# A change to a kernel

A Trainium2 kernel in raw Bass. Each change is traced through the code before it is run; then its result is given, and at the end why.

## The inputs

From the reference program:

~~~python
D_MODEL = 2048
BATCH = 1
SEQ = 256
DEPTH = 1
POOL_WINDOWS = (2, 4, 8, 16)
POOL_GROUPS = 4
POOL_WIDTH = D_MODEL // 2
POOL_GROUP_DIM = POOL_WIDTH // POOL_GROUPS
GLA_HEADS = 4
GLA_KEY_DIM = D_MODEL // 2
GLA_VALUE_DIM = D_MODEL
GLA_HEAD_K = GLA_KEY_DIM // GLA_HEADS
GLA_HEAD_V = GLA_VALUE_DIM // GLA_HEADS
GLA_GATE_RANK = 16
GLA_GATE_TAU = 16.0
GLA_CHUNK = 64
D_FF = -(-8 * D_MODEL // (3 * 256)) * 256
N_BRANCHES = 2
EPS = 1e-6
IN_SIZES = (POOL_WIDTH, GLA_KEY_DIM, GLA_KEY_DIM, GLA_VALUE_DIM, GLA_GATE_RANK, GLA_VALUE_DIM, N_BRANCHES * D_MODEL)
D_IN = sum(IN_SIZES)
DEPTH_2 = 2
MEM_TOKENS = 256
ROPE_THETA = 10000.0
Q_BLOCK = 128
MLA_HEADS = D_MODEL // 256
QK_NOPE_DIM = 128
QK_ROPE_DIM = 64
QK_HEAD_DIM = QK_NOPE_DIM + QK_ROPE_DIM
V_HEAD_DIM = 128
Q_LORA_RANK = D_MODEL // 4
KV_LORA_RANK = D_MODEL // 8
MLA_WIDTH = MLA_HEADS * V_HEAD_DIM
CONV_WIDTH = D_MODEL // 4
CONV_K = 3
MEM_HEADS = 4
MEM_HEAD_DIM = D_MODEL // 16
def setup_inputs(seed=0):
    out = dict(first_inputs(seed))
    for name, value in second_inputs(seed + 1).items():
        if name != "x":
            out[name + "_2"] = value
    return out
def setup_inputs(seed=0):
    import zlib
    import numpy as np
    out = dict(_drawn_inputs(seed))
    spreads = {}
    factors = {'b_branch_gates': 8.0,
     'q_norm_g_2': 8.0,
     'kv_norm_g_2': 8.0,
     'mem_norm_g_2': 8.0,
     'post_norm_g_2': 3.627}
    for name, (base, spread) in spreads.items():
        noise = np.random.default_rng([zlib.crc32(name.encode()), seed]).standard_normal(out[name].shape)
        drawn = base * np.exp(spread * noise) if base else spread * noise
        out[name] = __import__('jax').numpy.asarray(drawn.astype(out[name].dtype))
    for name, factor in factors.items():
        out[name] = (out[name] * factor).astype(out[name].dtype)
    return out
~~~

## The kernel

This version passes the check below. Parts that the changes do not touch are left out, as marked.

~~~python
from contextlib import ExitStack
import numpy as np
import concourse.bass as bass
from concourse import mybir
F32 = mybir.dt.float32
F32R = mybir.dt.float32r
I32 = mybir.dt.int32
ACT = mybir.ActivationFunctionType
ALU = mybir.AluOpType
AX = mybir.AxisListType
T = 256
DM = 2048
KD = DM // 128
# ... lines 14 to 22 stand in the diff
for _n, _w in (("mix_pre", 16), ("ffn_pre", 16), ("pre0", 16), ("pre1", 16), ("mem0", 16), ("mem1", 16),
               ("q0", 4), ("q1", 4), ("kv0", 2), ("kv1", 2), ("gla", 4), ("pool", 8), ("conv0", 12), ("conv1", 12)):
    GAINS[_n] = (_at, _w)
    _at += _w
G_END = _at
def shape_constants():
    c = np.zeros((128, C_END), np.float32)
    c[:, C_ID:C_ID + 128] = np.eye(128, dtype=np.float32)
    for l, m in enumerate(LEVELS):
# ... lines 32 to 44 stand in the diff
    for g, w in enumerate((2, 4, 8, 16)):
        for t in range(256):
            lo = max(t + 1 - w, 0)
            pm[lo:t + 1, g, t] = 1.0 / (t + 1 - lo)
            pm[t, g, t] -= 1.0
    pool = pm.astype(np.float32).reshape(2, 128, 1024).transpose(1, 0, 2).reshape(128, 2048)
    return c, np.ascontiguousarray(pool)
class Queues:
    def __init__(self, nc, ctx):
        self.nc, self.ctx = nc, ctx
        self.engines = {"sync": nc.sync, "gpsimd": nc.gpsimd, "scalar": nc.scalar, "vector": nc.vector,
                        "tensor": nc.tensor}
# ... lines 57 to 63 left out
    def put(self, engine, stage, fn, waits, by=1):
        sem = self.sem(stage)
        need = {}
        for w in waits:
            if w is not None:
                need[w[0]] = max(need.get(w[0], 0), w[1])
        for name, value in need.items():
            if self.waited[engine].get(name, 0) < value:
# ... lines 72 to 76 left out
    def pe(self, fn, *waits, stage="pe_bg"):
        return self.put("tensor", stage, fn, waits)
    def dve(self, fn, *waits, stage="dve_bg"):
        return self.put("vector", stage, fn, waits)
    def act(self, fn, *waits, stage="act_bg"):
        return self.put("scalar", stage, fn, waits)
    def pool(self, fn, *waits, stage="pool"):
        return self.put("gpsimd", stage, fn, waits)
    def dma(self, stage, out, in_, *waits):
        return self.put("sync", stage, lambda e: e.dma_start(out, in_), waits, by=16)
class Halves:
    def __init__(self, h, l):
        self.h, self.l, self.ready, self.read = h, l, {}, None
# ... lines 90 to 92 left out
        self.n = sum(w for _, w in cols)
        self.renews = ()
def turns(n):
    for _ in range(n):
        yield
def build(nc, a, cst, cpool, gains, out):
    with ExitStack() as ctx:
        q = Queues(nc, ctx)
        base = 1152
        def at(name, shape, off, dt=F32):
            return nc.alloc_sbuf_tensor_at(name, shape, dt, offset=base + int(off * 1024))
        ident = at("ident", [128, 128], 0)
# ... lines 105 to 113 stand in the diff
        RA, RB, RC = 68, 100, 132
        def halves(name, nk, off_h, off_l):
            return Halves(at(name + "h", [128, nk, T], off_h, F32R), at(name + "l", [128, nk, T], off_l, F32R))
        pm = [ctx.enter_context(nc.psum_tensor(f"pm{i}", [128, 2, 512], F32)) for i in range(2)]
        pb = {i: ctx.enter_context(nc.psum_tensor(f"pb{i}", [128, 512], F32)) for i in (4, 5, 6, 7)}
        pm_free = [(), ()]
        bank_free = {4: (), 5: (), 6: (), 7: ()}
        busy = set()
        done = {}
        def acquire(*banks):
            for b in banks:
                if b not in busy:
                    busy.add(b)
                    return b
            return None
        def release(b, *tokens):
            bank_free[b] = tokens
            busy.discard(b)
# ... lines 132 to 136 left out
        def spawn(g):
            gens.append(g)
# ... lines 139 to 144 left out
        def until(cond):
            n = 0
            while not cond():
                assert gens and n < 20000, "nothing left to wait for"
# ... lines 149 to 153 left out
        t_c = [q.dma("d_c0", ident[:, :], cst[:, C_ID:C_ID + 128])]
        def split(ps_view, dst, kt0, n, gname, gi, toks):
            if gname is None:
                h = q.act(lambda e: e.activation(dst.h[:, kt0:kt0 + n, :], ps_view, ACT.Copy), *toks, stage="act_h")
                return q.dve(lambda e: e.tensor_tensor(dst.l[:, kt0:kt0 + n, :], ps_view,
                                                       dst.h[:, kt0:kt0 + n, :].bitcast(F32), ALU.subtract),
                             h, stage="dve_l")
            for j in range(n):
                h = q.act(lambda e, j=j: e.activation(dst.h[:, kt0 + j, :], ps_view[:, j, :], ACT.Copy,
                                                      scale=gcol(gname, gi + j)), *toks, t_gain, stage="act_h")
            for j in range(n):
                l = q.dve(lambda e, j=j: e.scalar_tensor_tensor(
                    dst.l[:, kt0 + j, :], ps_view[:, j, :], gcol(gname, gi + j),
                    dst.h[:, kt0 + j, :].bitcast(F32), ALU.mult, ALU.subtract), h, t_gain, stage="dve_l")
            return l
        def transposes(src, toks, nft, dst, kt0, gname=None, gi=0, free=(), after=None, lead=2):
            pending = None
            yield from turns(lead)
            def evacuate(p):
                b, i, n, t = p
                view = pb[b][:, 0:n * T].rearrange("p (n t) -> p n t", t=T)
                l = split(view, dst, kt0 + i, n, gname, gi + i, (t, *free))
                release(b, l)
                for j in range(n):
                    dst.ready[kt0 + i + j] = l
            for i in range(0, nft, 2):
                n = min(2, nft - i)
                while (b := acquire(6, 7)) is None:
                    if pending:
                        evacuate(pending)
                        pending = None
                    yield
                def run(e, i=i, n=n, b=b):
                    for j in range(n):
                        for half in range(2):
                            o = j * T + half * 128
                            ins = e.transpose(pb[b][:, o:o + 128], src(i + j, half), ident[:, :])
                    return ins
                t = q.pe(run, t_c[0], *bank_free[b], *toks(i), *(toks(i + 1) if n == 2 else ()), stage="pe_t")
                if pending:
                    evacuate(pending)
                pending = (b, i, n, t)
                if after is not None:
                    after(t)
                yield
            evacuate(pending)
        def copy_transposed(src, toks, nft, dst, put, free=(), after=None):
            yield from turns(2)
            for i in range(0, nft, 2):
                n = min(2, nft - i)
                while (b := acquire(6, 7)) is None:
                    yield
                def run(e, i=i, n=n, b=b):
                    for j in range(n):
                        for half in range(2):
                            o = j * T + half * 128
                            ins = e.transpose(pb[b][:, o:o + 128], src(i + j, half), ident[:, :])
                    return ins
                t = q.pe(run, t_c[0], *bank_free[b], *toks, stage="pe_t")
                yield
                view = pb[b][:, 0:n * T].rearrange("p (n t) -> p n t", t=T)
                c = q.act(lambda e, i=i, n=n, view=view: e.activation(dst(i, n), view, ACT.Copy), t, *free)
                release(b, c)
# ... lines 217 to 219 left out
        def rstd(parts, n, toks, into):
            width = parts[1]
            s = parts[0]
            if n > 1:
                r = stat(2)
                t = q.dve(lambda e: e.tensor_reduce(r, s.rearrange("p (h c) -> p h c", h=2), AX.X, ALU.add), *toks)
# ... lines 226 to 229 left out
            t = q.dve(lambda e: e.tensor_scalar(v, s2, 1.0 / width, EPS, ALU.mult, ALU.add), *toks)
            return q.pool(lambda e: e.tensor_tensor(into, v, neg_half, ALU.pow), t, t_nh)
        junk_t = [None]
        def squares(src, ssout, *toks):
            n = 1
            for d in src.shape[1:]:
                n *= d
            junk_t[0] = q.act(lambda e: e.activation(junk[:, 0:n], src, ACT.Square, accum_out=ssout),
                              *toks, junk_t[0])
            return junk_t[0]
# ... lines 240 to 242 left out
        def load(j):
# ... lines 244 to 247 left out
            for ap, w in g.cols:
                loads[j] = q.dma(f"d_w{j % NRAW}", r[:, :, o:o + w],
                                 ap[kts[0] * 128:(kts[-1] + 1) * 128, :].rearrange("(k p) n -> p k n", p=128), free)
                o += w
        def emit_split(j):
# ... lines 253 to 256 left out
            if g.gain is None:
                th = q.act(lambda e: e.activation(h[:, 0:n], r[:, 0:n], ACT.Copy), loads[j], free, stage="act_w")
                tl = q.dve(lambda e: e.tensor_tensor(l[:, 0:n], r[:, 0:n], h[:, 0:n].bitcast(F32), ALU.subtract),
                           th, stage="dve_w")
            else:
                for i, k in enumerate(kts):
                    s = slice(i * g.n, (i + 1) * g.n)
                    th = q.act(lambda e, s=s, k=k: e.activation(h[:, s], r[:, s], ACT.Copy, scale=gcol(g.gain, k)),
                               loads[j], free, t_gain, stage="act_w")
                for i, k in enumerate(kts):
                    s = slice(i * g.n, (i + 1) * g.n)
                    tl = q.dve(lambda e, s=s, k=k: e.scalar_tensor_tensor(
                        l[:, s], r[:, s], gcol(g.gain, k), h[:, s].bitcast(F32), ALU.mult, ALU.subtract),
                        th, t_gain, stage="dve_w")
            split_done.append(tl)
            if j + NRAW < len(slabs):
                load(j + NRAW)
        def stream(groups):
            for g in groups:
                for i in range(0, len(g.kts), g.per):
                    slabs.append((g, g.kts[i:i + g.per]))
# ... lines 278 to 284 left out
            for g in groups:
                until(lambda: pm_free[pair] is not None)
                acc, free = pm[pair], pm_free[pair]
                pm_free[pair] = None
                first, last = g.kts[0], g.kts[-1]
                for i in range(0, len(g.kts), g.per):
# ... lines 291 to 294 left out
                    for m, k in enumerate(kts):
                        until(lambda: k in g.act.ready)
                        def run(e, k=k, m=m, h=h, l=l):
                            s = slice(m * g.n, (m + 1) * g.n)
                            for half in range(2):
                                t = slice(half * 128, half * 128 + 128)
# ... lines 301 to 303 left out
                                ins = e.matmul(o, g.act.l[:, k, t], h[:, s], start=False, stop=(k == last))
                            return ins
                        tok = q.pe(run, split_done[n], g.act.ready[k], *free, stage="pe_w")
                        free = ()
                        pump()
                    pe_done.append(tok)
                    n += 1
                g.act.read = tok
                for act in g.renews:
                    act.ready.clear()
# ... lines 314 to 324 left out
        t_x = [q.dma(f"d_xc{c}", X0[:, :, c * 512:(c + 1) * 512], x_in[:, :, c * 512:(c + 1) * 512]) for c in range(4)]
        t_gain = q.dma("d_g", gain[:, :], gains)
        neg_half = stat(2)
        t_nh = q.pool(lambda e: e.memset(neg_half, -0.5))
# ... lines 329 to 331 left out
        def start():
# ... lines 333 to 335 left out
            for i, _ in enumerate(g):
                if i < 8:
                    half, c = i // 4, i % 4
                    toks.append(squares(X0[:, half, c * 512:(c + 1) * 512], ss1[:, half * 4 + c:half * 4 + c + 1], t_x[c]))
# ... lines 340 to 345 left out
        p_tm = at("p_tm", [128, 2, 1024], RB)
        dT = at("dT", [128, 8, T], RB + 16)
        poolM = at("poolM", [128, 2, 4, T], RC + 16)
        wpool = at("wpool", [128, 8, T], RC + 24)
        paT = halves("paT", 8, RC + 32, RC + 40)
        def fin_p(c):
            def fin(acc, tok, free_now):
# ... lines 353 to 355 left out
                for half in range(2):
                    t = q.act(lambda e, half=half: e.activation(
                        p_tm[:, half, c * 512:(c + 1) * 512], acc[:, half, :], ACT.Copy, scale=rs1[:, half:half + 1]),
                        tok, done["rs1"])
                free_now(t)
                yield from turns(2)
                for i in range(2):
                    ft0 = 4 * c + 2 * i
                    while (b := acquire(4, 5)) is None:
                        yield
                    def run(e, ft0=ft0, b=b):
                        for j in range(2):
                            for h in range(2):
                                ins = e.matmul(pb[b][:, j * T:(j + 1) * T], p_tm[:, h, (ft0 + j) * 128:(ft0 + j + 1) * 128],
                                               poolM[:, h, ft0 // 2, :], start=(h == 0), stop=(h == 1))
                        return ins
                    t1 = q.pe(run, t, done["pm"], *bank_free[b])
                    yield
                    t2 = q.dve(lambda e, ft0=ft0, b=b: e.tensor_copy(
                        dT[:, ft0:ft0 + 2, :], pb[b][:, :].rearrange("p (n t) -> p n t", t=T)), t1)
                    def run2(e, ft0=ft0, b=b):
                        for j in range(2):
                            for h in range(2):
                                ins = e.matmul(pb[b][:, j * T:(j + 1) * T], wpool[:, ft0 + h, j * 128:(j + 1) * 128],
                                               dT[:, ft0 + h, :], start=(h == 0), stop=(h == 1))
                        return ins
                    yield from turns(2)
                    t3 = q.pe(run2, t2, done["wp"])
                    yield
                    l = split(pb[b][:, :].rearrange("p (n t) -> p n t", t=T), paT, ft0, 2, "pool", ft0, (t3,))
                    release(b, l)
                    paT.ready[ft0] = paT.ready[ft0 + 1] = l
                    done["pool_pe"] = t3
                    done["pool_dve"] = l
# ... lines 390 to 395 stand in the diff
        glrT = at("glrT", [32, T], 218.5)
        def constants():
            done["pm"] = q.dma("d_pm", poolM[:, :, :, :].rearrange("p a g t -> p (a g t)"), cpool)
            yield from turns(4)
            done["wp"] = q.dma("d_wp", wpool[:, :, :], a["w_pool"][0].rearrange("g (c p) d -> p (g c) d", p=128))
            yield from turns(4)
# ... lines 402 to 410 stand in the diff
            while "rs1" not in done:
                yield
            for half in range(2):
                t = q.act(lambda e, half=half: e.activation(glr[:, half, :], acc[:, half, 0:16], ACT.Copy,
                                                            scale=rs1[:, half:half + 1]), tok, done["rs1"])
            free_now(t)
            yield from turns(2)
            while (b := acquire(6, 7)) is None:
                yield
            def run(e):
                for half in range(2):
                    ins = e.transpose(pb[b][0:16, half * 128:half * 128 + 128], glr[:, half, :], ident[:, :])
                return ins
            t = q.pe(run, t, t_c[0], *bank_free[b], stage="pe_t")
            yield
            t = q.dve(lambda e: e.tensor_copy(glrT[0:16, :], pb[b][0:16, 0:T]), t, t_one)
            release(b, t)
            yield from turns(2)
            tl = []
            for i in range(4):
                half, c = i // 2, i % 2
                while (b := acquire(4, 5)) is None:
                    yield
                t1 = q.pe(lambda e, half=half, c=c, b=b: e.matmul(
                    pb[b][:, :], glrT[0:17, half * 128:half * 128 + 128], wgu[:, c * 512:(c + 1) * 512],
                    start=True, stop=True), t, done["wgu"], *bank_free[b])
                yield
                lo = la[:, half, c * 512:(c + 1) * 512]
                t2 = q.dve(lambda e, lo=lo, b=b: e.tensor_scalar(lo, pb[b][:, :], 0.0, None, ALU.min), t1)
                tm = latmp[:, i, :]
                t3 = q.dve(lambda e, lo=lo, tm=tm, b=b: e.scalar_tensor_tensor(tm, lo, -2.0, pb[b][:, :],
                                                                               ALU.mult, ALU.add), t2)
                release(b, t3)
                yield
                t4 = q.act(lambda e, tm=tm: e.activation(tm, tm, ACT.Exp, scale=-1.0), t3)
                tl.append((lo, tm, t2, t4))
            yield
            ends = []
            for lo, tm, t2, t4 in tl:
# ... lines 450 to 458 stand in the diff
        oTp = [halves(f"oT{h}", 4, RC + 8 * h, RC + 8 * h + 4) for h in range(4)]
        class Heads:
            read = None
            ready = {}
            class part:
                def __init__(self, which):
                    self.which = which
                def __getitem__(self, i):
                    p, k, t = i
                    return (oTp[k // 4].h if self.which == "h" else oTp[k // 4].l)[p, k % 4, t]
            h, l = part("h"), part("l")
        oT = Heads()
        oT.ready = {}
        STG = [at(f"stg{i}", [128, 2, 512], 180 + 4 * i) for i in range(2)]
# ... lines 473 to 486 stand in the diff
                if ring4_free[i] is not None:
                    f = ring4_free[i]
                    ring4_free[i] = None
                    return i, f
            return None
        def fin_qk(h):
            def fin(acc, tok, free_now):
                while done["head"] < h - 2 or (s := take4()) is None:
                    yield
                i, f = s
                S = ring4[i]
                for half in range(2):
# ... lines 499 to 506 stand in the diff
                    hin[h, "q" if ft < 2 else "k"] = c
# ... lines 508 to 514 stand in the diff
                for half in range(2):
                    t = q.act(lambda e, half=half: e.activation(HV[h][:, half, :], acc[:, half, :], ACT.Copy,
                                                                scale=rs1[:, half:half + 1]), tok, done["rs1"],
                              done["x0T"], done["x0sq"], done["pool_pe"])
                free_now(t)
                hin[h, "v"] = t
                yield
                spawn(head(h))
            return fin
        rsil = {}
        def fin_r(h):
            def fin(acc, tok, free_now):
                while (s := take4()) is None:
                    yield
                i, f = s
                for half in range(2):
                    t = q.act(lambda e, half=half: e.activation(ring4[i][:, half, :], acc[:, half, :], ACT.Silu,
                                                                scale=rs1[:, half:half + 1]), tok, *f)
                free_now(t)
                rsil[h] = (i, t)
                yield
# ... lines 536 to 542 stand in the diff
            busy.update((4, 5))
# ... lines 544 to 681 stand in the diff
            if h == 3:
                done["gla_end"] = to
            oT_h = oTp[h]
            oT_h.ready = {}
            lastt = []
            yield from transposes(lambda ft, half: R[:, half, ft * 128:(ft + 1) * 128], lambda ft: on, 4, oT_h, 0,
                                  "gla", 0, free=(to,), after=lastt.append)
            ring4_free[ri] = (lastt[-1],)
            for k in range(4):
                oT.ready[h * 4 + k] = oT_h.ready[k]
            done["oT", h] = True
        mixT = halves("mixT", 16, RB, RB + 16)
# ... lines 694 to 698 left out
        def fin_gate(c, br):
            i = bi_n[0] % 2
            bi_n[0] += 1
            def fin(acc, tok, free_now):
                bt = q.dma(f"d_bi{i}", BI[i][:, :], b_br[br:br + 1, c * 512:(c + 1) * 512].broadcast_to([128, 512]),
                           bi_free[i])
                while (s := take4()) is None:
# ... lines 706 to 708 left out
                for half in range(2):
                    t = q.dve(lambda e, half=half: e.scalar_tensor_tensor(
                        G[:, half, :], acc[:, half, :], rs1[:, half:half + 1], BI[i][:, :], ALU.mult, ALU.add), tok, bt, *f)
# ... lines 712 to 718 left out
        def fin_branch(c, br):
            def fin(acc, tok, free_now):
# ... lines 721 to 724 left out
                t = q.dve(lambda e: e.tensor_tensor(G[:, :, :], acc[:, :, :], G[:, :, :], ALU.mult), tok, tg)
# ... lines 726 to 732 left out
                t = q.dve(lambda e: e.tensor_tensor(G0[:, :, :], G0[:, :, :], G[:, :, :], ALU.add), t, done["ga", c])
                ring4_free[r] = (t,)
                lastt = []
                yield
                yield from transposes(lambda ft, half: G0[:, half, ft * 128:(ft + 1) * 128], lambda ft: (t,), 4, mixT,
                                      4 * c, free=(done["gla_end"],), after=lastt.append)
                ring4_free[r0] = (lastt[-1],)
                done["mix", c] = lastt[-1]
            return fin
        X = at("X", [128, 2, DM], RC)
# ... lines 743 to 746 left out
        mkT = [at(f"mkT{l}", [128, 4, T], 200 + 8 * l) for l in range(2)]
        mv = [at(f"mv{l}", [128, 2, 512], 204 + 8 * l) for l in range(2)]
        x2T = halves("x2T", 16, RB, RB + 16)
        def fin_out(c, WOt, BCt, bct, ssq, tag, prior=()):
            def fin(acc, tok, free_now):
# ... lines 752 to 754 left out
                for half in range(2):
                    w.append(squares(acc[:, half, :], ssq[:, half * 4 + c:half * 4 + c + 1], tok))
                cs = slice(c * 512, (c + 1) * 512)
                for half in range(2):
                    t = q.dve(lambda e, half=half: e.tensor_tensor(WOt[:, half, cs], acc[:, half, :], BCt[:, cs], ALU.mult),
# ... lines 760 to 764 left out
        def residual(tag, WOt, Xt, ssq, xt, dstT, gname, sq_next, rs_next, free, out_dma=False):
            while any((tag, c) not in done for c in range(4)) or (tag == "wo1" and "X" not in done):
# ... lines 767 to 771 left out
            def add(c):
                cs = slice(c * 512, (c + 1) * 512)
                for half in range(2):
                    txs[c, half] = q.dve(lambda e, half=half: e.scalar_tensor_tensor(
                        Xt[:, half, cs], WOt[:, half, cs], r[:, half:half + 1], Xt[:, half, cs], ALU.mult, ALU.add),
                        tr, done[tag, c][0], xt())
            if out_dma:
                o = out.rearrange("b (h p) d -> p (b h) d", p=128)
                for c in range(4):
                    add(c)
                    for half in range(2):
                        done["out"] = q.dma("d_out", o[:, half, c * 512:(c + 1) * 512],
# ... lines 784 to 786 left out
            add(0)
            for c in range(4):
                if c < 3:
                    add(c + 1)
                yield from transposes(lambda ft, half: Xt[:, half, (4 * c + ft) * 128:(4 * c + ft + 1) * 128],
                                      lambda ft: (txs[c, 0], txs[c, 1]), 4, dstT, 4 * c, gname, 4 * c, free=free(),
                                      after=lastt.append, lead=0)
                for half in range(2):
                    sq.append(squares(Xt[:, half, c * 512:(c + 1) * 512],
# ... lines 796 to 799 left out
        def bcast(name, dst, src, *w):
            done[name] = q.dma("d_bc", dst[:, :], src.broadcast_to([128, DM]), *w)
        def reload_x(w):
            for c in range(4):
                yield from turns(3)
                t = q.dma("d_x", X[:, :, c * 512:(c + 1) * 512], x_in[:, :, c * 512:(c + 1) * 512], *w)
            done["X"] = t
        def mem_prep():
            while ("mix", 3) not in done:
                yield
            yield from turns(8)
# ... lines 811 to 813 left out
            tm = []
            for c in range(4):
                yield from turns(3)
                tm.append(q.dma(f"d_m{c}", MEM[:, :, c * 512:(c + 1) * 512], m_in[:, :, c * 512:(c + 1) * 512], *w))
# ... lines 818 to 821 left out
            for _ in transposes(lambda ft, half: MEM[:, half, ft * 128:(ft + 1) * 128], lambda ft: (tm[ft // 4],), 16, memT, 0,
                                free=(hT.read,), lead=2):
                if i < 8:
                    half, c = i // 4, i % 4
                    sq.append(squares(MEM[:, half, c * 512:(c + 1) * 512], ssm[:, half * 4 + c:half * 4 + c + 1], tm[c]))
# ... lines 827 to 830 left out
        MST = [at(f"mst{i}", [128, 2, 512], 188 + 4 * i) for i in range(2)]
        def fin_mk(l):
            def fin(acc, tok, free_now):
                while "rsm" not in done:
                    yield
                S = MST[l]
                for half in range(2):
                    t = q.act(lambda e, half=half: e.activation(S[:, half, :], acc[:, half, :], ACT.Copy,
                                                                scale=rsm[:, half:half + 1]), tok, done["rsm"])
# ... lines 840 to 842 left out
                yield from copy_transposed(lambda ft, half: S[:, half, ft * 128:(ft + 1) * 128], (t,), 4,
                                           lambda i, n: mkT[l][:, i:i + n, :], put)
            return fin
        def fin_mv(l):
            def fin(acc, tok, free_now):
                while "rsm" not in done:
                    yield
                for half in range(2):
                    t = q.act(lambda e, half=half: e.activation(mv[l][:, half, :], acc[:, half, :], ACT.Copy,
                                                                scale=rsm[:, half:half + 1]), tok, done["rsm"])
# ... lines 853 to 857 left out
        FST = [at(f"fst{i}", [128, 2, 512], RC + 32 + 4 * i) for i in range(2)]
# ... lines 859 to 863 left out
        def take2(free_list):
            for i in range(len(free_list)):
                if free_list[i] is not None:
# ... lines 867 to 871 left out
        def fin_fgate(c):
            def fin(acc, tok, free_now):
                while (s := take2(fst_free)) is None or ("rs", "wo1") not in done:
                    yield
                i, f = s
                for half in range(2):
                    t = q.act(lambda e, half=half: e.activation(FST[i][:, half, :], acc[:, half, :], ACT.Silu,
                                                                scale=rs2[:, half:half + 1]), tok, done["rs", "wo1"], *f)
# ... lines 880 to 883 left out
        def fin_fup(c, part, kt0):
            def fin(acc, tok, free_now):
# ... lines 886 to 888 left out
                S = FST[i]
                for half in range(2):
                    t = q.dve(lambda e, half=half: e.scalar_tensor_tensor(
                        S[:, half, :], acc[:, half, :], rs2[:, half:half + 1], S[:, half, :], ALU.mult, ALU.mult), tok, tg)
# ... lines 893 to 903 left out
        def fin_down(part, c):
            def fin(acc, tok, free_now):
                cs = slice(c * 512, (c + 1) * 512)
# ... lines 907 to 950 left out
        def rope_tables():
# ... lines 952 to 989 left out
            ts = t
# ... lines 991 to 999 left out
        def rope(src, dst, heads, toks, free):
# ... lines 1001 to 1008 left out
            t1 = q.dve(lambda e: e.tensor_tensor(v[1], x2, sb_, ALU.mult))
            q.dve(lambda e: e.tensor_tensor(v[2], x2, cb, ALU.mult))
            t2 = q.dve(lambda e: e.tensor_tensor(v[3], x1, sb_, ALU.mult))
# ... lines 1012 to 1017 left out
        def layer(l):
# ... lines 1019 to 1035 left out
            def fin_ql(acc, tok, free_now):
# ... lines 1037 to 1039 left out
                S = S2[i]
                for half in range(2):
                    t = q.act(lambda e, half=half: e.activation(S[:, half, :], acc[:, half, :], ACT.Copy,
                                                                scale=rs[:, half:half + 1]), tok, rs_tok(), *f, *prior())
# ... lines 1044 to 1051 left out
            def fin_kv(acc, tok, free_now):
# ... lines 1053 to 1055 left out
                S = S2[i]
                for half in range(2):
                    t = q.act(lambda e, half=half: e.activation(S[:, half, 0:320], acc[:, half, 0:320], ACT.Copy,
                                                                scale=rs[:, half:half + 1]), tok, rs_tok(), *f, *prior())
# ... lines 1060 to 1107 left out
            def attend(lane, scores, keys, v, scale, gate_ap, gate_key, kt, extra):
# ... lines 1109 to 1112 left out
                P, PT = Pt[lane], PTt[lane]
# ... lines 1114 to 1367 left out
        def G(act, w, c0, n, fin, kts=k16, per=2, gain=None):
            return Group(act, [(w[:, c0:c0 + n], n)], kts, per, fin, gain)
        groups = [G(hT, w_in, o_p + 512 * c, 512, fin_p(c)) for c in range(2)]
        groups.append(G(hT, w_in, o_g, 16, fin_g, per=16))
# ... lines 1372 to 1476 left out
~~~

## The check

Each version is built for the chip and then run in the instruction-level simulator with its race detector on. The run must end, and the outputs must be finite and agree with the reference within bounds. A version can fail by a data race, a semaphore race, a deadlock, NaN or inf, wrong values, a read of memory that it has not written, or a refusal by the build. The simulator fills memory that was never written with NaN and refuses most reads of bytes that still belong to an earlier tile.

## Change 1, to the kernel above

~~~diff
--- before.py
+++ after.py
@@ -14,9 +14,9 @@
 DFF = 5632
 EPS = 1e-6
 NRAW, NSPLIT, AHEAD = 6, 4, 3
-LEVELS = (32, 16, 8, 4, 2, 1)
+LEVELS = (64, 32, 16, 8, 4, 2, 1)
 TWO_PI = 6.283185307179586
-C_ID, C_M, C_MASK, C_DEC, C_INV = 0, 128, 128 + 896, 128 + 2 * 896, 256 + 2 * 896
+C_ID, C_M, C_MASK, C_INV = 0, 128, 128 + 1536, 128 + 1536 + 448
 C_END = C_INV + 32
 GAINS = {}
 _at = 0
@@ -32,13 +32,14 @@
         for i in range(128):
             ref = (i // (2 * m)) * 2 * m + m - 1
             lo, hi = (ref + 1, i) if i > ref else (i + 1, ref)
-            c[lo:hi + 1, C_M + l * 128 + i] = 1.0 / 16.0
+            for o in ((l,) if l < 4 else (l, l + 4)):
+                c[lo:hi + 1, C_M + o * 128 + i] = 1.0 / 16.0
             if i <= ref:
-                c[i, C_MASK + l * 128 + ref + 1:C_MASK + l * 128 + ref + 1 + m] = 1.0 / 16.0
+                o = C_MASK + l * 64 + (i // (2 * m)) * m
+                c[i, o:o + m] = 1.0 / 16.0
     for i in range(128):
-        c[(i // 64) * 64:i + 1, C_M + 6 * 128 + i] = 1.0 / 16.0
-        c[i, C_MASK + 6 * 128 + i] = 1.0 / 16.0
-        c[i + 1:(i // 64) * 64 + 64, C_DEC + i] = 1.0 / 16.0
+        c[i + 1:, C_M + 7 * 128 + i] = 1.0 / 16.0
+        c[:i + 1, C_M + 11 * 128 + i] = 1.0 / 16.0
     inv = 1.0 / (np.float32(10000.0) ** (np.arange(0, 64, 2, dtype=np.float32) / np.float32(64)))
     c[:, C_INV:C_INV + 32] = inv.astype(np.float32)
     pm = np.zeros((256, 4, 256), np.float64)
@@ -105,9 +106,9 @@
         gain = at("gain", [128, G_END], 0.5)
         st = at("st", [128, 256], 1.5)
         junk = at("junk", [128, 512], 2.5)
-        cM = at("cM", [128, 896], 4.5)
-        cMask = at("cMask", [128, 7, 128], 8)
-        cDec = at("cDec", [128, 128], 11.5)
+        cM = at("cM", [128, 1536], 208.5, F32R)
+        cM0 = at("cM0", [128, 1536], 188)
+        cMask = at("cMask", [128, 448], 4.5)
         raw = [at(f"raw{i}", [128, 1024], 12 + 4 * i) for i in range(NRAW)]
         wh = [at(f"wh{i}", [128, 1024], 36 + 4 * i, F32R) for i in range(NSPLIT)]
         wl = [at(f"wl{i}", [128, 1024], 52 + 4 * i, F32R) for i in range(NSPLIT)]
@@ -390,6 +391,8 @@
                     yield
             return fin
         la = at("la", [128, 2, 1024], RB + 8)
+        laH = at("laH", [128, 2, 1024], RB, F32R)
+        laL = at("laL", [128, 2, 1024], RB + 8, F32R)
         latmp = at("latmp", [128, 4, 512], RB + 24)
         wgu = at("wgu", [17, 1024], 214.5)
         glr = at("glr", [128, 2, 16], 219.5)
@@ -402,9 +405,10 @@
             q.dma("d_wgu", wgu[0:16, :], a["w_gate_up"][0])
             done["wgu"] = q.dma("d_wgu", wgu[16:17, :], a["b_gate"])
             yield
-            q.dma("d_cm", cM[:, :], cst[:, C_M:C_M + 896])
-            q.dma("d_cm", cMask[:, :, :].rearrange("p a b -> p (a b)"), cst[:, C_MASK:C_MASK + 896])
-            done["cM"] = q.dma("d_cm", cDec[:, :], cst[:, C_DEC:C_DEC + 128])
+            q.dma("d_cm", cM0[:, :], cst[:, C_M:C_M + 1536])
+            t = q.dma("d_cm", cMask[:, :], cst[:, C_MASK:C_MASK + 448])
+            yield from turns(4)
+            done["cM"] = q.dve(lambda e: e.tensor_copy(cM[:, :], cM0[:, :]), t)
         late_loads.append(constants)
         t_one = q.dve(lambda e: e.memset(glrT[:, :], 1.0))
         def fin_g(acc, tok, free_now):
@@ -450,9 +454,15 @@
                 t5 = q.act(lambda e, tm=tm: e.activation(tm, tm, ACT.Ln, bias=1.0), t4)
                 ends.append((lo, tm, t2, t5))
             yield
-            for lo, tm, t2, t5 in ends:
+            while 7 not in paT.ready:
+                yield
+            for i, (lo, tm, t2, t5) in enumerate(ends):
+                half, cs = i // 2, slice((i % 2) * 512, (i % 2) * 512 + 512)
                 t6 = q.dve(lambda e, lo=lo, tm=tm: e.tensor_tensor(lo, lo, tm, ALU.subtract), t2, t5)
-            done["la"] = t6
+                t7 = q.act(lambda e: e.activation(laH[:, half, cs], lo, ACT.Copy), t6, done["pool_pe"])
+                t8 = q.dve(lambda e: e.tensor_tensor(laL[:, half, cs], lo, laH[:, half, cs].bitcast(F32), ALU.subtract), t7)
+                yield
+            done["la"] = t8
         HV = [at(f"hv{h}", [128, 2, 512], RC + 8 * h) for h in range(4)]
         HQ = [at(f"hq{h}", [128, 2, T], RC + 8 * h + 4) for h in range(4)]
         HK = [at(f"hk{h}", [128, 2, T], RC + 8 * h + 6) for h in range(4)]
@@ -473,14 +483,9 @@
         G2 = [at(f"g2{i}", [128, 2, 512], 200.5 + 4 * i) for i in range(2)]
         ring4 = [STG[0], STG[1], G2[0], G2[1]]
         ring4_free = [(), (), (), ()]
-        Sst = at("Sst", [128, 2, 512], 188)
-        AT = at("AT", [128, 2, 128], 192)
-        TMP = at("TMP", [128, 7, 128], 193)
-        ktm = [at(f"ktm{i}", [128, 2, T], 208.5 + 2 * i) for i in range(2)]
-        kexp = at("kexp", [128, 2, T], 212.5)
-        E = at("E", [128, 2, 7, T], RB + 16)
-        eg = at("eg", [128, 2, 4], 220)
-        ktm_free = [None, None]
+        TMP = at("TMP", [128, 2, 448], 188)
+        AT = at("AT", [128, 3, 128], 192)
+        E = at("E", [128, 2, 8, T], RB + 16)
         hin = {}
         def take4():
             for i in range(4):
@@ -499,8 +504,6 @@
                     t = q.act(lambda e, half=half: e.activation(S[:, half, :], acc[:, half, :], ACT.Copy,
                                                                 scale=rs1[:, half:half + 1]), tok, done["rs1"], *f)
                 free_now(t)
-                tk = q.dve(lambda e: e.tensor_copy(ktm[h % 2][:, :, :], S[:, :, 256:512]), t, ktm_free[h % 2])
-                hin[h, "ktm"] = tk
                 w = (done["x0T"], done["x0sq"], done["pool_pe"])
                 last = []
                 def put(ft, c, tr):
@@ -508,7 +511,7 @@
                     last.append(tr)
                 yield from copy_transposed(lambda ft, half: S[:, half, ft * 128:(ft + 1) * 128], (t,), 4,
                                            lambda i, n: (HQ if i == 0 else HK)[h][:, :, :], put, free=w)
-                ring4_free[s[0]] = (tk, last[-1])
+                ring4_free[s[0]] = (last[-1],)
             return fin
         def fin_v(h):
             def fin(acc, tok, free_now):
@@ -536,7 +539,7 @@
             return fin
         done["head"] = -1
         done["e_free"] = ()
-        done["S_free"] = None
+        done["at_free"] = None
         def head(h):
             while done["head"] != h - 1 or "la" not in done or (4 in busy) or (5 in busy):
                 yield
@@ -544,138 +547,109 @@
             Q, K, V = HQ[h], HK[h], HV[h]
             fr = {4: bank_free[4], 5: bank_free[5]}
             lat = done["la"]
-            te = []
             pending = None
-            def decay_exp(b, ft, half, lo, n, t1):
+            def decay_exp(b, ft, half, lo, t1):
                 ts = slice(half * 128, half * 128 + 128)
-                t = q.act(lambda e: e.activation(E[:, ft, lo:lo + n, ts],
-                                                 pb[b][:, 0:n * 128].rearrange("p (l t) -> p l t", l=n), ACT.Exp),
+                t = q.act(lambda e: e.activation(E[:, ft, lo:lo + 4, ts],
+                                                 pb[b][:, :].rearrange("p (l t) -> p l t", l=4), ACT.Exp),
                           t1, *done["e_free"])
                 fr[b] = (t,)
                 return t
             for ft in range(2):
                 for half in range(2):
                     c0 = h * 256 + ft * 128
-                    for b, lo, n in ((4, 0, 4), (5, 4, 3)):
-                        t1 = q.pe(lambda e: e.matmul(pb[b][:, 0:n * 128], la[:, half, c0:c0 + 128],
-                                                     cM[:, lo * 128:(lo + n) * 128], start=True, stop=True),
-                                  lat, done["cM"], *fr[b])
+                    for b, lo, o in ((4, 0, 0), (5, 4, 512 + 512 * half)):
+                        def sums(e):
+                            e.matmul(pb[b][:, :], laH[:, half, c0:c0 + 128], cM[:, o:o + 512], start=True, stop=False)
+                            return e.matmul(pb[b][:, :], laL[:, half, c0:c0 + 128], cM[:, o:o + 512], start=False, stop=True)
+                        t1 = q.pe(sums, lat, done["cM"], *fr[b])
                         if pending:
-                            te = (decay_exp(*pending),)
-                        pending = (b, ft, half, lo, n, t1)
+                            decay_exp(*pending)
+                        pending = (b, ft, half, lo, t1)
                         yield
-            te = (decay_exp(*pending),)
+            te = decay_exp(*pending)
             yield
-            def dec(e):
-                for half in range(2):
-                    ins = e.matmul(pb[4][:, half * T:half * T + T], cDec[:, :], la[:, half, h * 256:h * 256 + 256],
-                                   start=True, stop=True)
-                return ins
-            t1 = q.pe(dec, *fr[4])
-            done["la_read"] = t1
-            xt = []
-            for l, m in enumerate(LEVELS):
+            for l, m in enumerate((*LEVELS, 128)):
                 v = E[:, :, l, :].rearrange("p f (b s m) -> p f b s m", s=2, m=m)
                 for s, src, key in ((0, K, "k"), (1, Q, "q")):
                     sv = src[:, :, :].rearrange("p f (b s m) -> p f b s m", s=2, m=m)
                     for f in range(2):
                         tx = q.dve(lambda e, v=v, sv=sv, s=s, f=f: e.tensor_tensor(
-                            v[:, f, :, s, :], v[:, f, :, s, :], sv[:, f, :, s, :], ALU.mult), *te, hin[h, key])
+                            v[:, f, :, s, :], v[:, f, :, s, :], sv[:, f, :, s, :], ALU.mult), te, hin[h, key])
                 if l % 2 == 1:
                     yield
-            ge = E[:, :, 6, :].rearrange("p f (c t) -> p f c t", c=4)
-            t5 = q.dve(lambda e: e.tensor_copy(eg[:, :, :], ge[:, :, :, 63]), *te, done["S_free"])
-            qe = E[:, :, 6, :]
-            t6 = q.dve(lambda e: e.scalar_tensor_tensor(qe, Q[:, :, :], 1.0 / 16.0, qe, ALU.mult, ALU.mult), t5)
-            t2 = q.act(lambda e: e.activation(kexp[:, :, :], pb[4][:, :].rearrange("p (h f) -> p h f", h=2), ACT.Exp),
-                       t1, hin.get("kexp"))
-            kd = ktm[h % 2]
-            tk = q.dve(lambda e: e.tensor_tensor(kd[:, :, :], kd[:, :, :], kexp[:, :, :], ALU.mult), t2, hin[h, "ktm"])
-            hin["kexp"] = tk
-            fr = {4: (t2,), 5: fr[5]}
+            yield from turns(2)
+            while (b2 := acquire(6, 7)) is None:
+                yield
+            def levels(e, half, b):
+                ts = slice(half * 128, half * 128 + 128)
+                for l, m in enumerate(LEVELS):
+                    for ft in range(2):
+                        rhs = E[:, ft, l, ts].rearrange("p (b s m) -> p b s m", s=2, m=m)[:, :, 1, :]
+                        ins = e.matmul(pb[b][:, l * 64:l * 64 + 64], E[:, ft, l, ts], rhs, start=(ft == 0), stop=(ft == 1))
+                return ins
+            def blocks(e):
+                for half in range(2):
+                    ts = slice(half * 128, half * 128 + 128)
+                    for ft in range(2):
+                        e.matmul(pb[b2][:, ts], K[:, ft, ts], Q[:, ft, ts], start=(ft == 0), stop=(ft == 1))
+                for ft in range(2):
+                    ins = e.matmul(pb[b2][:, 256:384], E[:, ft, 7, 0:128], E[:, ft, 7, 128:256], start=(ft == 0),
+                                   stop=(ft == 1))
+                return ins
+            tb = q.pe(blocks, hin[h, "k"], hin[h, "q"], tx, *bank_free[b2])
+            tl = [q.pe(lambda e: levels(e, half, 4 + half), tx, *fr[4 + half]) for half in range(2)]
             yield
+            tc = q.act(lambda e: e.activation(AT[:, 2, :], pb[b2][:, 256:384], ACT.Copy, scale=1.0 / 16.0), tb,
+                       done["at_free"])
+            ta = []
             for half in range(2):
-                ts = slice(half * 128, half * 128 + 128)
-                def prod(e, b, ls):
-                    for n, l in enumerate(ls):
-                        for ft in range(2):
-                            lhs = E[:, ft, l, ts] if l < 6 else K[:, ft, ts]
-                            rhs = E[:, ft, l, ts] if l < 6 else Q[:, ft, ts]
-                            ins = e.matmul(pb[b][:, n * 128:n * 128 + 128], lhs, rhs, start=(ft == 0), stop=(ft == 1))
-                    return ins
-                t1 = q.pe(lambda e: prod(e, 4, range(0, 4)), t6, *fr[4])
-                t2 = q.pe(lambda e: prod(e, 5, range(4, 7)), *fr[5])
-                yield
-                t3 = q.dve(lambda e: e.tensor_tensor(TMP[:, 0:4, :], pb[4][:, :].rearrange("p (l t) -> p l t", l=4),
-                                                     cMask[:, 0:4, :], ALU.mult), t1, done.get("tmp"))
-                t4 = q.dve(lambda e: e.tensor_tensor(TMP[:, 4:7, :], pb[5][:, 0:384].rearrange("p (l t) -> p l t", l=3),
-                                                     cMask[:, 4:7, :], ALU.mult), t2)
-                fr = {4: (t3,), 5: (t4,)}
-                ta = q.dve(lambda e, half=half: e.tensor_reduce(AT[:, half, :], TMP[:, :, :].rearrange("p l t -> p t l"),
-                                                                AX.X, ALU.add), t3, t4, done["S_free"])
-                done["tmp"] = ta
-                yield
-            ts_ = None
+                ta.append(q.dve(lambda e: e.scalar_tensor_tensor(
+                    AT[:, half, :], pb[b2][:, half * 128:half * 128 + 128], 1.0 / 16.0, ident[:, :], ALU.mult, ALU.mult),
+                    tb, t_c[0], done["at_free"]))
+            release(b2, tc, ta[1])
+            tm = []
+            for half in range(2):
+                tm.append(q.dve(lambda e: e.tensor_tensor(TMP[:, half, :], pb[4 + half][:, 0:448], cMask[:, :], ALU.mult),
+                                tl[half], done["cM"], done.get("tmp")))
+                fr[4 + half] = (tm[half],)
+            for l, m in enumerate(LEVELS):
+                for half in range(2):
+                    v = AT[:, half, :].rearrange("p (b s m) -> p b s m", s=2, m=m)[:, :, 1, :]
+                    ta[half] = q.dve(lambda e: e.tensor_tensor(
+                        v, v, TMP[:, half, l * 64:l * 64 + 64].rearrange("p (b m) -> p b m", m=m), ALU.add),
+                        ta[half], tm[half])
+                if l % 3 == 2:
+                    yield
+            done["tmp"] = ta[1]
+            yield from turns(2)
             osq = stat(2)
             ors = stat(2)
             on = []
-            last_s_read = None
             while h not in rsil:
                 yield
             ri, rt = rsil[h]
             R = ring4[ri]
-            for half in range(2):
-                tsl = slice(half * 128, half * 128 + 128)
-                to = q.pe(lambda e, half=half: e.matmul(pb[4][:, :], AT[:, half, :], V[:, half, :], start=True, stop=False,
-                                                        skip_group_check=True), ta, hin[h, "v"], *fr[4])
-                for sub in range(2):
-                    c = half * 2 + sub
-                    rows = slice(sub * 64, sub * 64 + 64)
-                    tok64 = slice(c * 64, c * 64 + 64)
-                    if c > 0:
-                        def inter(e, rows=rows, tok64=tok64):
-                            for ft in range(2):
-                                ins = e.matmul(pb[4][rows, :], E[:, ft, 6, tok64], Sst[:, ft, :], start=False,
-                                               stop=(ft == 1), skip_group_check=True)
-                            return ins
-                        to = q.pe(inter, ts_)
-                        last_s_read = to
-                    if c < 3:
-                        while (b2 := acquire(6, 7)) is None:
-                            yield
-                        t1s = []
-                        for ft, b in ((0, 5), (1, b2)):
-                            t1s.append(q.pe(lambda e: e.matmul(
-                                pb[b][:, :], kd[rows, half, ft * 128:ft * 128 + 128], V[rows, half, :],
-                                start=True, stop=True), tk, *(fr[5] if b == 5 else bank_free[b])))
-                        yield
-                        for ft, b in ((0, 5), (1, b2)):
-                            if c == 0:
-                                t2 = q.dve(lambda e: e.tensor_copy(Sst[:, ft, :], pb[b][:, :]), t1s[ft], done["S_free"])
-                            else:
-                                t2 = q.dve(lambda e: e.scalar_tensor_tensor(
-                                    Sst[:, ft, :], Sst[:, ft, :], eg[:, ft, c:c + 1], pb[b][:, :], ALU.mult, ALU.add),
-                                    t1s[ft], ts_, last_s_read)
-                            if b == 5:
-                                fr[5] = (t2,)
-                            else:
-                                release(b, t2)
-                        ts_ = t2
-                        yield from turns(2)
-                yield
-                ts2 = squares(pb[4][:, :], osq[:, half:half + 1], to)
+            to0 = q.pe(lambda e: e.matmul(pb[4][:, :], AT[:, 0, :], V[:, 0, :], start=True, stop=True),
+                       ta[0], hin[h, "v"], *fr[4])
+            def second(e):
+                e.matmul(pb[5][:, :], AT[:, 2, :], V[:, 0, :], start=True, stop=False)
+                return e.matmul(pb[5][:, :], AT[:, 1, :], V[:, 1, :], start=False, stop=True)
+            to = q.pe(second, tc, ta[1], *fr[5])
+            yield
+            for half, tok in ((0, to0), (1, to)):
+                po = pb[4 + half]
+                ts2 = squares(po[:, :], osq[:, half:half + 1], tok)
                 v1, r1 = stat(1), ors[:, half:half + 1]
-                t = q.dve(lambda e, half=half, v1=v1: e.tensor_scalar(v1, osq[:, half:half + 1], 1.0 / 512, EPS,
-                                                                      ALU.mult, ALU.add), ts2)
-                t = q.pool(lambda e, v1=v1, r1=r1: e.tensor_tensor(r1, v1, neg_half[:, 0:1], ALU.pow), t)
-                yield
-                t = q.dve(lambda e, half=half, r1=r1: e.scalar_tensor_tensor(
-                    R[:, half, :], pb[4][:, :], r1, R[:, half, :], ALU.mult, ALU.mult), t, rt)
+                t = q.dve(lambda e: e.tensor_scalar(v1, osq[:, half:half + 1], 1.0 / 512, EPS, ALU.mult, ALU.add), ts2)
+                t = q.pool(lambda e: e.tensor_tensor(r1, v1, neg_half[:, 0:1], ALU.pow), t)
+                yield
+                t = q.dve(lambda e: e.scalar_tensor_tensor(
+                    R[:, half, :], po[:, :], r1, R[:, half, :], ALU.mult, ALU.mult), t, rt)
                 on.append(t)
-                fr[4] = (t,)
+                fr[4 + half] = (t,)
             done["e_free"] = (to,)
-            done["S_free"] = to
-            ktm_free[h % 2] = to
+            done["at_free"] = to
             release(4, *fr[4])
             release(5, *fr[5])
             done["head"] = h
~~~

### Trace

1. The hunks in order.
 - LEVELS gains 64. The constants become 12 blocks of 128 columns (C_M, 1536) and a compact mask of 448, and C_DEC goes.
 - `cM` (F32R) sits at 208.5, `cM0` at 188, `cMask` at 4.5.
 - `laH` is at RB=100. `laL` is at 108, which is also `la`'s address.
 - `constants` loads `cM0` and `cMask` on d_cm, then a DVE copy makes `cM`.
 - `fin_g` waits for paT 7 and splits `la`.
 - Sst, ktm, kexp, eg and cDec go. `TMP` is at 188, `AT` at 192, and `E` has 8 levels at 116.
 - `fin_qk` loses the ktm copy.
 - `head` is rewritten on banks 4 and 5 plus one of 6/7, with tokens tx, tb, tl, tc, ta, tm, to0, to.

2. Addresses.
 - `cM` is 6144 bytes: 208.5 to 214.5, ending where `wgu` starts. G2 ends at 208.5.
 - `cM0` spans 188 to 194. `TMP` takes 3584 bytes, to 191.5. `AT` takes 192 to 193.5.
 - `cMask` ends at 6.25, below raw at 12.
 - `E` is 2·8·256·4 = 16 KiB, 116 to 132, ending exactly at RC where HV[0] starts. These sizes fit.

3. Do TMP and AT overwrite `cM0` before it is copied? The copy's token is `done["cM"]`, awaited by `sums`. The TMP write names `done["cM"]`. The AT write waits tb, a PE instruction issued after `sums`, and matmuls complete in program order. The copy waits for the second d_cm token, which is 32 if these are the only two DMAs on that semaphore, so both loads have landed. Closed.

4. `laH` covers `p_tm` (100 to 108), which `run` in `fin_p` reads. The new loop has `while 7 not in paT.ready`, then `t7` waits `done["pool_pe"]`. Entry 7 is set for c=1, i=1. The c=0 generator is spawned a whole group earlier and precedes it in the list, so the latest `t3` covers both c values on the in-order PE. Could this wait stall for ever? `fin_g` has released its banks by `release(b, t3)`, and `head` cannot take 4 and 5 without `la`. `fin_p` can therefore finish.

5. `laL` over `lo`: t7 reads lo after t6, and t8 subtracts in place, element on element, after t7. The 512-column slices map to i = 0..3 as half = i//2 and column = i%2, matching `lo`. The final t8 follows all four on DVE. `E` covers latmp (124 to 132), whose last read is t6 of i=3, ordered before t8, then `sums`, then Exp. It covers dT too, read by t3 and ordered through t7. No gap.

6. Constants by hand. Blocks 0..3 are levels 64, 32, 16, 8, shared. Level 4 (m=4) is written at blocks 4 and 8, level 6 at 6 and 10. Block 7 sums i+1 to 127, block 11 sums 0 to i. Half 0 uses o=512 (blocks 4..7), half 1 uses o=1024 (blocks 8..11). Slot 7 thus holds key decay to the end of half 0 and query decay from the start of half 1, which is what the cross product needs. At i=ref the slice is empty and the exponent is 0.

7. Mask and products. For m=64, keys 0..63 pass in columns 0..63. For m=32, row 70 has b=1, columns 64+32..64+63. For m=1, even row i passes column i/2. `rhs` picks s=1, giving b·m = 64 columns, and AT's view takes the same columns in the same order. The levels cover each pair j<i once, and the diagonal comes from K·Q times ident/16. The slots with both operands from s=1 are finite and masked by 0. The cross block is scaled by 1/16. The arithmetic is complete without Sst.

8. PSUM groups: each level opens and closes ft=0,1 before the next start, so clearing the bank's bits does no harm to finished data. In `second`, both matmuls target pb[5] with start then accumulate. The `rhs` is three-dimensional against a flat 64-column output; counts match (m=1 gives 64·1). The Trainium skill gives no rule against it.

9. Banks 4/5 in the decay loop: first trip sums to 4, then sums to 5 and Exp of 4 sets fr[4]; the third `sums` waits it. The last Exp sets fr[5], and `levels` waits fr[4+half]. Next come the tm reads, then to0 and `second` wait fr again. Closed.

10. Bank b2: `tc` (ACT, columns 256:384) waits only tb and at_free, and `ta` (DVE, columns 0:256) only those and t_c[0]. Nothing orders them. The Trainium skill's PSUM page says ScalarE and VectorE reads of one bank and quadrant at once collide, reads included. This is a real hazard on the chip. The bytes are disjoint and both only read. Whether the race detector reports two reads cannot be settled here: in `fin_out`, `squares` and a DVE multiply also read one `acc`, but the multiply's full wait list is left out. It stays open.

11. DVE chain on AT: level l waits `ta[half]` from level l-1 and `tm[half]`. `done["tmp"] = ta[1]` is last on DVE. to0 waits ta[0]; `second` waits tc and ta[1]. The next head's AT writes wait at_free = to.

12. Removed waits. `la_read` is no longer set; printed lines show no reader. The ring slot now waits only `last[-1]`, and S is read only by PE transposes once the copy is gone. The oT writes over V/Q/K wait to; the DVE reads of Q and K precede tb. mixT over laH/laL waits gla_end, a later PE token.

13. Acquiring 6/7 with 4 and 5 held: `transposes` evacuates its pending bank when it cannot acquire, and `copy_transposed` releases without needing 4 or 5. No cycle.

14. Weighing: layout, constants, masks and token chains hold. The riskiest new access is `laH` over `p_tm`, closed by `t6, done["pool_pe"]` after the paT wait. The one open fault is the unordered ACT and DVE read of b2, which would be a bank conflict if read pairs are reported. The forecast leans to a pass, with that conflict as the chief alternative.

Verdict before the run: it passes the check (chance of passing: 60 in 100).

### Result

The version failed with a data race.

~~~text
PsumBankConflict: PSUM bank conflict (core 0): DVE READ(pb6) and the earlier Activation READ(pb6) both use PSUM bank 6, partitions 0-31, and nothing orders them: the earlier instruction is Activation instruction #113 and engine DVE is only synchronized with Activation instructions through #112.
Prior Instruction I-1574 : ACT Activation wait:S[pe_bg]>=21 out=[dt.float32@AT_119_set+256:[[384, 128], [1, 128]]] in=[dt.float32@pb6_set+256:[[512, 128], [1, 128]], 0, 0.0625, 0] func=ActivationFunctionType.Copy  update:S[act_bg]++1
Current Instruction I-1577 : DVE TensorScalarPtr wait:S[d_c0]>=16 out=[dt.float32@AT_119_set:[[384, 128], [1, 128]]] in=[dt.float32@pb6_set:[[512, 128], [1, 128]], 0.0625, dt.float32@ident_49_set:[[128, 128], [1, 128]]] op0=AluOpType.mult reverse0=False op1=AluOpType.mult reverse1=False apply_transpose=False is_tensor_scalar_addr=False is_scalar_tensor_tensor=True is_tensor_tensor_scan=False negate_second_output=False  update:S[dve_bg]++1
~~~

## Trying a fix

Step 10 found this: ACT I-1574 is `tc`, reading pb6 columns 256:384, and DVE I-1577 is the first `ta`, reading pb6 from column 0. DVE knows Activation only through #112; `tc` is #113. Each `ta` must wait `tc`.

~~~diff
--- before.py
+++ after.py
@@ -607,5 +607,5 @@
                 ta.append(q.dve(lambda e: e.scalar_tensor_tensor(
                     AT[:, half, :], pb[b2][:, half * 128:half * 128 + 128], 1.0 / 16.0, ident[:, :], ALU.mult, ALU.mult),
-                    tb, t_c[0], done["at_free"]))
+                    tb, tc, t_c[0], done["at_free"]))
             release(b2, tc, ta[1])
             tm = []
~~~

With `tc` awaited, both DVE reads of the bank follow the Activation read, and `release` still hands on `tc` and `ta[1]`. `tc` waits only `tb` and the earlier `to`, so no cycle arises, and no space is added. Banks 4 and 5 are safe: `squares` precedes the DVE multiply through `ts2` and the pool token. The remaining risk is a fault later in `head`, or in reused addresses, that the first stop hid. Chance of passing: 83 in 100.

The patched version passed the check.

The run confirms that the new wait removes the reported conflict and shows no further fault in the check; the patched version was not run on a chip. The patch cures the fault. It gives up the overlap of `tc` with the two `ta` reads on that bank, which is the overlap that was unsafe. With this cure both `ta` reads come after `tc`, but only the first needs to name it, since the second follows it on DVE's queue.

## Why change 1 failed

The rule stands in the Trainium skill's PSUM page: two different engines on one bank and 32-partition quadrant at once collide, reads against reads and disjoint columns included. On trn2 an overlap raises `PSUM_COLLISION`, and colliding readers mostly get wrong data. A run of this version on a chip would therefore be at fault whenever the two reads overlap; this kernel itself was not run on one. Before the change, `head` read its `b2` bank with DVE alone.

The trace in hindsight. Step 10 found the exact pair and cited the rule that decides it, then left it open with "Whether the race detector reports two reads cannot be settled here". It looked for support in `fin_out`, whose DVE wait list is left out. Step 14 then forecast a pass over a hazard already called real. The printed wait lists were enough: `tb` is shared, `done["at_free"]` is `None` for the first head and the earlier head's `to` after that, and no DVE wait on these reads names the new ACT token. The rule makes no exception for two reads.

The printed code also shows the pattern ordered elsewhere: in `split`, the DVE read of the bank waits for `h`, the ACT read's token. The patched version gives the `ta` reads the same kind of wait.

To carry over. When a change lets two of TensorE, ScalarE and VectorE access one PSUM bank in the same 32-partition quadrant, check that a wait, direct or through other waits, orders one access after the other, even where both only read disjoint columns; a shared wait on the producing matmul does not order two readers.
